# A change to a kernel

A Trainium2 kernel in raw Bass. Each change is traced through the code before it is run; then its result is given, and at the end why.

## The inputs

From the reference program:

~~~python
D_MODEL = 1024
BATCH = 1
SEQ = 256
DEPTH = 1
DEC_BATCH = 8
DEC_SEQ = 4
PAST_LEN = 2048
PAGE_SIZE = 128
D_MIX = D_MODEL
W_RWKV = D_MIX // 2
N_R = 64
H_R = W_RWKV // N_R
LORA_W = D_MODEL // 16
LORA_A = D_MODEL // 16
LORA_G = D_MODEL // 8
R_PROJ = 3 * W_RWKV + LORA_W + LORA_A + LORA_G
GN_EPS = 64e-5
W_GDN = D_MIX - W_RWKV
D_G = 128
H_G = W_GDN // D_G
GDN_CONV_DIM = 3 * W_GDN
CONV_W = 4
G_PROJ = GDN_CONV_DIM + W_GDN + 2 * H_G
P_TOT = R_PROJ + G_PROJ
GDN_CHUNK = 64
N_MEM = 256
H_X = 4
D_X = D_MODEL // H_X
N_EXPERTS = 32
TOP_K = 4
D_FF = D_MODEL
SWIGLU_LIMIT = 7.0
SWIGLU_ALPHA = 1.702
MOE_BLOCK = 128
RMS_EPS = 1e-6
kernel_name = 'hymba_rwkv7_gdn_memx_moe_step'
F32 = jnp.float32
~~~

The reference program's inputs, by name, type and shape:

~~~text
x_prompt: float32 [1, 256, 1024]
x_sample: float32 [8, 4, 1024]
mem_prompt: float32 [1, 256, 1024]
state_rwkv: float32 [1, 8, 8, 64, 64]
state_rwkv_shift: float32 [1, 8, 1792]
state_gdn: float32 [1, 8, 4, 128, 128]
state_gdn_conv: float32 [1, 8, 3, 1536]
cache_mem_k: float32 [1, 8, 256, 4, 256]
cache_mem_v: float32 [1, 8, 256, 4, 256]
norm_mix: float32 [1, 1024]
w_in: float32 [1, 1024, 3848]
mu_shift: float32 [1, 1792]
w0: float32 [1, 512]
w2_decay: float32 [1, 64, 512]
a0: float32 [1, 512]
a2_iclr: float32 [1, 64, 512]
g2_gate: float32 [1, 128, 512]
k_k: float32 [1, 512]
k_a: float32 [1, 512]
r_k: float32 [1, 8, 64]
lnx_w: float32 [1, 512]
lnx_b: float32 [1, 512]
conv_w: float32 [1, 4, 1536]
a_log: float32 [1, 4]
dt_bias: float32 [1, 4]
gdn_norm_w: float32 [1, 128]
w_out: float32 [1, 1024, 1024]
norm_cross: float32 [1, 1024]
norm_mem: float32 [1, 1024]
wq_x: float32 [1, 1024, 1024]
wk_x: float32 [1, 1024, 1024]
wv_x: float32 [1, 1024, 1024]
wo_x: float32 [1, 1024, 1024]
norm_ffn: float32 [1, 1024]
router_w: float32 [1, 1024, 32]
router_b: float32 [1, 32]
w1_e: float32 [1, 32, 1024, 2048]
b1_e: float32 [1, 32, 2048]
w2_e: float32 [1, 32, 1024, 1024]
b2_e: float32 [1, 32, 1024]
final_norm: float32 [1024]
~~~

## The kernel

This version passes the check below. Parts that the changes do not touch are left out, as marked.

~~~python
from contextlib import ExitStack
import concourse.bass as bass
from concourse import mybir
F32 = mybir.dt.float32
I32 = mybir.dt.int32
ALU = mybir.AluOpType
ACT = mybir.ActivationFunctionType
AXX = mybir.AxisListType.X
P = 128
D = 1024
KC = D // P
TP, NB, TS = 256, 8, 4
NS = NB * TS
T = TP + NS
TILES = [(0, P), (P, P), (TP, NS)]
HR, NR = 8, 64
HG, DG = 4, 128
PAIRS = HR * NR // P
# ... lines 19 to 29 left out
NM = 256
HX, DX = 4, 256
NE, TOPK = 32, 4
# ... lines 33 to 40 left out
        self.sem, self.n = sem, 0
# ... lines 42 to 45 left out
    def step(self, eng, ins):
        self.inc(ins)
        eng.wait_ge(self.sem, self.n)
# ... lines 49 to 65 left out
        def sb(st, name, shape, dt=F32, side="left"):
            return st.enter_context(nc.sbuf_tensor(name, shape, dt, side=side))
        ps = outer.enter_context(nc.psum_tensor("ps", [P, 8, 512], F32))
        ident = sb(outer, "ident", [P, P])
        ones = sb(outer, "ones", [P, P])
        x = sb(outer, "x", [P, 3, D])
        g8 = sb(outer, "g8", [P, 4, KC])
        stat = sb(outer, "stat", [P, 3, 4])
# ... lines 74 to 78 left out
                turned = sem("turned")
# ... lines 80 to 125 left out
        self.nc, self.a, self.outer, self.sb = nc, a, outer, sb
    def start(self):
        sem = semaphores(self.nc, self.outer, "ah")
# ... lines 129 to 141 left out
    st = ExitStack()
# ... lines 143 to 146 left out
        m.kvb, m.stat = kvb, stat
# ... lines 148 to 159 left out
    m.stri = sb(st, "stri", [P, P])
# ... lines 161 to 169 left out
    m.gate = sb(st, "gate", [P, PAIRS, T])
# ... lines 171 to 193 left out
        sem = semaphores(nc, states, "st")
# ... lines 195 to 210 left out
        self.kind, self.i, self.group, self.at, self.n = kind, i, group, at, n
# ... lines 212 to 215 left out
        at = 0
# ... lines 217 to 230 left out
        sem = semaphores(nc, st, "in")
        lvl, tri, tr64, tr4, stri, head64, blk4, bm4 = m.lvl, m.tri, m.tr64, m.tr4, m.stri, m.head64, m.blk4, m.bm4
        vec, sc, xm = m.vec, m.sc, m.xm
        hT = m.yT
# ... lines 235 to 238 left out
        row, shr, cvr = rc[0:1 + NB, 0:R_PROJ], rc[0:NB, 0:R_PROJ], rc[0:NB * NJ, R_PROJ:]
        memx = rc[:, 0:2 * D].rearrange("p (i d) -> p i d", i=2)
        junk = m.hTm[:, :, :].rearrange("p c n -> p (c n)").rearrange("p (i n) -> p i n", i=2)
        stat = m.stat
# ... lines 243 to 321 left out
        pairs = range(PAIRS)
# ... lines 323 to 326 left out
        turned, turned_ok = sem("turned"), sem("turned_ok")
# ... lines 328 to 332 left out
        rows_t, moved, stored = sem("rows_t"), sem("moved"), sem("stored")
        bt, x_ok, ex, ln, gs, gc, gm_ok, egc = (sem(n) for n in ("bt", "x", "ex", "ln", "gs", "gc", "gm", "egc"))
# ... lines 335 to 908 left out
def over(ap, n, at=1):
    v = ap.unsqueeze(at)
    shape = list(v.shape)
    shape[at] = n
    return v.broadcast_to(shape)
def invert(nc, sb, ps, ident, m, name, flats, groups):
    with ExitStack() as st:
        sem = semaphores(nc, st, name)
# ... lines 917 to 937 left out
        bank = {q: i % 8 for i, q in enumerate(order)}
# ... lines 939 to 1004 left out
        self.nc, self.ident, self.ps, self.hTm, self.kT, self.vtm = nc, ident, ps, hTm, kT, vtm
# ... lines 1006 to 1008 left out
        self.summed, self.kept = sem("kv_sum"), sem("kv_kept")
        self.stored = [sem(f"kv_out{j}") for j in range(2)]
# ... lines 1011 to 1053 left out
def sample_step(nc, a, out, sb, ps, ident, ones, m):
    with ExitStack() as st:
        sem = semaphores(nc, st, "sa")
# ... lines 1057 to 1086 left out
        turned, kept, picked = sem("turned"), [sem("kept_v"), sem("kept_a")], sem("picked")
        r_ok, r0_ok, zg_ok, vm_ok, small, ug_ok, un_ok, ym, um_ok, ugm_ok = (
            sem(n) for n in ("r", "r0", "zg", "vm", "small", "ug", "un", "ym", "um", "ugm"))
        upd, upd_ok, gst, faded, gst_ok, back, back_ok = (
            sem(n) for n in ("upd", "upd_ok", "gst", "faded", "gst_ok", "back", "back_ok"))
        dch = Count(sem("dve"))
        with nc.Block() as block:
# ... lines 1094 to 1129 left out
            def _(pe):
# ... lines 1131 to 1185 left out
                for j in range(2):
                    for e in range(NB):
                        for h in range(HG):
                            at = 256 * e + NS * (HG * j + h)
# ... lines 1190 to 1331 left out
            def _(act):
                act.wait_ge(dd, 1)
                nc.scalar.activation(dt[:, :], dt[:, :], ACT.Exp).then_inc(de, 1)
# ... lines 1335 to 1356 left out
def prompt_chunks(nc, out, sb, ps, ident, ones, m):
    with ExitStack() as st:
        sem = semaphores(nc, st, "pc")
# ... lines 1360 to 1373 left out
        with ExitStack() as s1:
# ... lines 1375 to 1386 left out
            with nc.Block() as block:
# ... lines 1388 to 1438 left out
                def _(dve):
                    for q in by_dve:
# ... lines 1441 to 1460 left out
                        else:
                            u = PAIRS * q[1]
                            dst = mb if q[0] == "mb" else mk
                            nc.vector.tensor_tensor(dst[:, u:u + PAIRS], b.rearrange("p (u j t) -> p u j t", u=PAIRS, j=2),
                                                    over(m.tr64h[:, :, :], PAIRS), ALU.mult).then_inc(v_done, 1)
                @block.scalar
                def _(act):
                    def turn(q):
# ... lines 1469 to 1477 left out
                        if q[0] in ("bt", "at"):
                            dst = be_tm if q[0] == "bt" else ka_tm
# ... lines 1480 to 1484 left out
                    for i in range(2):
                        nc.scalar.activation(dt[:, 4 * i:4 * i + 4], dt[:, 4 * i:4 * i + 4], ACT.Exp).then_inc(de, 1)
# ... lines 1487 to 1622 left out
        turned, kept, stored = (sem(n) for n in ("turned2", "kept", "stored"))
        with nc.Block() as block:
# ... lines 1625 to 1636 left out
            def _(sp):
                sp.dma_start(out[4][0, 0].rearrange("h k v -> k h v"), ss[:, :, :]).then_inc(stored, 16)
                sp.wait_ge(kept, 1)
                sp.dma_start(out[2][0, 0].rearrange("(q h) v k -> (h v) q k", h=2), rr[:, :, :]).then_inc(stored, 16)
                sp.wait_ge(stored, 32)
# ... lines 1642 to 1645 left out
def read_out(nc, sb, ps, ident, eps, m, ahead):
    with ExitStack() as st:
        sem = semaphores(nc, st, "ro")
# ... lines 1649 to 1652 left out
        zeroed, v_ok, root, spread, turned, kept = (sem(n) for n in ("zeroed", "var", "root", "spread", "turned", "kept"))
# ... lines 1654 to 1657 left out
        with nc.Block() as block:
# ... lines 1659 to 1669 left out
            def _(act):
                act.wait_ge(v_ok, 1)
                nc.scalar.activation(mom[:, 2, :], mom[:, 1, :], ACT.Sqrt, bias=eps[:, 1:2], scale=1.0 / NR).then_inc(
# ... lines 1673 to 1679 left out
            def _(dve):
# ... lines 1681 to 1691 left out
                nc.vector.tensor_tensor(y[:, 0:16, :], y[:, 0:16, :], over(mom[:, 2, 0:16], NR, 2), ALU.mult).then_inc(
# ... lines 1693 to 1700 left out
                nc.vector.tensor_tensor(g[:, :, :], g[:, :, :], over(mom[:, 3, 0:9], DG, 2), ALU.mult).then_inc(gok, 1)
# ... lines 1702 to 1751 left out
def project_add(nc, sb, ps, ident, x, yT, wt, w_in, name, load):
    with ExitStack() as st:
        sem = semaphores(nc, st, name)
        summed, part_ok = sem("summed"), sem("part_ok")
        part = sb(st, f"{name}_p", [P, DX])
        tiles = [(i, half) for half in range(2) for i in range(2)]
        with nc.Block() as block:
# ... lines 1759 to 1762 left out
            def _(pe):
                def prompt(k):
                    i, half = tiles[k]
                    pe.wait_ge(w_in[half], 16)
# ... lines 1767 to 1770 left out
                    ins.then_inc(summed, 1)
                for k in range(3):
                    prompt(k)
                for c in range(KC):
                    for j in range(4):
                        ins = nc.tensor.matmul(ps[NS * j:NS * j + NS, 4, 0:DX], yT[:, c, TP:T],
                                               wt[:, c, DX * j:DX * j + DX], start=(c == 0), stop=(c == KC - 1),
                                               tile_position=(0, NS * j))
                ins.then_inc(summed, 1)
# ... lines 1780 to 1784 left out
                ins.then_inc(summed, 1)
            @block.scalar
            def _(act):
                act.wait_ge(summed, 4)
                nc.scalar.copy(part[:, :], ps[:, 4, 0:DX]).then_inc(part_ok, 1)
            @block.vector
            def _(dve):
                for k, (i, half) in enumerate(tiles):
                    dve.wait_ge(summed, k + 1 + (k == 3))
                    v = x[:, i, 512 * half:512 * half + 512]
                    nc.vector.tensor_tensor(v, v, ps[:, k, :], ALU.add)
                dve.wait_ge(summed, 6)
                v = x[:NS, 2, :].rearrange("p (h d) -> p h d", h=2)
                nc.vector.tensor_tensor(v, v, ps[:NS, 5:7, :], ALU.add)
def attention(nc, a, out, ahead, sb, ps, ident, ones, x, g8, stat, eps, norm_stage, kT, vtm):
    with ExitStack() as st:
        sem = semaphores(nc, st, "at")
        h_tm = sb(st, "ah_tm", [P, 3, D])
        hT = sb(st, "ahT", [P, KC, T])
# ... lines 1804 to 1812 left out
        with ExitStack() as s1:
            sem = semaphores(nc, s1, "q")
            summed = sem("q_sum")
            with nc.Block() as block:
# ... lines 1817 to 1823 left out
                def _(pe):
                    pe.wait_ge(ahead.wq_in, 16)
                    for n in range(KC):
# ... lines 1827 to 1829 left out
                        ins.then_inc(summed, 1)
                @block.scalar
                def _(act):
                    for n in range(KC):
                        act.wait_ge(summed, n + 1)
# ... lines 1835 to 1838 left out
def prompt_attention(nc, sb, ps, ident, qT, kT, v, oT):
    with ExitStack() as st:
        sem = semaphores(nc, st, "pa")
# ... lines 1842 to 1844 left out
        s_done, mx_ok, e_ok, n_ok, turned, t_ok, o_done, d = (
            sem(n) for n in ("scores", "max", "exp", "norm", "turned", "t_ok", "o_done", "chain"))
        ch = Count(d)
        with nc.Block() as block:
# ... lines 1849 to 1873 left out
            def _(dve):
# ... lines 1875 to 1878 left out
                for h in range(HX):
                    dve.wait_ge(e_ok, 2 * h + 2)
                    ch.step(dve, nc.vector.reciprocal(mx[:, 2, 2 * h:2 * h + 2], mx[:, 1, 2 * h:2 * h + 2]))
                    nc.vector.tensor_tensor(pr[:, 2 * h:2 * h + 2, :], pr[:, 2 * h:2 * h + 2, :],
                                            over(mx[:, 2, 2 * h:2 * h + 2], NM, 2), ALU.mult).then_inc(n_ok, 1)
# ... lines 1884 to 1887 left out
            def _(act):
                for u in range(8):
                    act.wait_ge(mx_ok, u // 2 + 1)
                    nc.scalar.activation(pr[:, u, :], ps[:, u // 2, NM * (u % 2):NM * (u % 2) + NM], ACT.Exp,
                                         bias=mx[:, 0, u:u + 1], accum_out=mx[:, 1, u:u + 1]).then_inc(e_ok, 1)
# ... lines 1893 to 1898 left out
        sem = semaphores(nc, st, "ca")
# ... lines 1900 to 1915 left out
def sample_attention(nc, sb, ps, ident, qT, oT, cache):
    with ExitStack() as st:
        sem = semaphores(nc, st, "sx")
# ... lines 1919 to 1925 left out
        zeroed, q_ok, turned, kt_v, kt_a, s_done, mx_ok, e_ok, p_ok, pt_done, pm_ok, o_done, o_ok, ot_done = (
            sem(n) for n in ("zeroed", "q_ok", "turned", "kt_v", "kt_a", "s_done", "mx_ok", "e_ok", "p_ok", "pt_done",
                             "pm_ok", "o_done", "o_ok", "ot_done"))
        ch = Count(sem("chain"))
        with nc.Block() as block:
# ... lines 1931 to 1947 left out
            def _(pe):
                def scores(b):
                    pe.wait_ge(kt_v, 2 * b + 2)
                    pe.wait_ge(kt_a, 2 * b + 2)
                    for dc in range(2):
                        for h in range(HX):
                            n, r = 2 * h + dc, slice(NS * h, NS * h + NS)
                            ins = nc.tensor.matmul(ps[r, 0, 0:NM], qm[:, n, b, :], kbT[:, b % 2, n, :],
                                                   start=(b == 0 and dc == 0), stop=(b == NB - 1 and dc == 1),
                                                   tile_position=(0, NS * h))
# ... lines 1958 to 1979 left out
                for b in range(NB):
                    pe.wait_ge(v_in[b % NV], 16 * (b // NV + 1))
                    for mt in range(2):
                        for h in range(HX):
                            r = slice(NS * h, NS * h + NS)
                            ins = nc.tensor.matmul(ps[r, 2, 0:DX], pm[:, mt, b, r], cache.v[b % NV][:, mt, DX * h:DX * h + DX],
                                                   start=(b == 0 and mt == 0), stop=(b == NB - 1 and mt == 1),
                                                   tile_position=(0, NS * h))
# ... lines 1988 to 2023 left out
            def _(act):
# ... lines 2025 to 2027 left out
                nc.scalar.activation(pr[:, :], ps[:, 0, 0:NM], ACT.Exp, bias=mx[:, 0:1], accum_out=mx[:, 1:2]).then_inc(
                    e_ok, 1)
                act.wait_ge(o_done, NB)
                nc.scalar.copy(os_[:, :], ps[:, 2, 0:DX]).then_inc(o_ok, 1)
CAP = 64
# ... lines 2033 to 2041 left out
def experts(nc, a, out, ahead, sb, ps, ident, ones, x, g8, stat, eps, norm_stage):
    with ExitStack() as st:
        sem = semaphores(nc, st, "mo")
# ... lines 2045 to 2051 left out
        code = sb(st, "code", [P, 3, NE])
        gate = sb(st, "gate_e", [P, 3, NE])
        tab = sb(st, "tab", [1, LIST + 2], I32)
# ... lines 2055 to 2061 stand in the diff
            for h in range(2):
                sp.dma_start(w2[:, h].unsqueeze(1), w2_d[h][:, 0:1]).then_inc(w2_in[h], 16)
# ... lines 2064 to 2071 stand in the diff
        off = sb(st, "off", [P, 2, 3])
        xe = sb(st, "xe", [P, 512])
        xeT = sb(st, "xeT", [P, 2, HK, CAP])
# ... lines 2075 to 2078 left out
        b1_in = [sem(f"b1_in{s}") for s in range(2)]
        w1_half, w2_half = sem("w1_half"), sem("w2_half")
        w1_done, cmb_done, gath_done, xt_done, gt_done, at_done, w2_done = (
            sem(n) for n in ("w1_done", "cmb_done", "gath_done", "xt_done", "gt_done", "at_done", "w2_done"))
# ... lines 2083 to 2092 stand in the diff
        with nc.Block() as block:
# ... lines 2094 to 2100 stand in the diff
                    e = expert(k)
                    for h in range(2):
                        sp.wait_ge((w2_half, w2_done)[h], k)
                        sp.dma_start(w2[:, h].unsqueeze(1), w2_d[h][:, e]).then_inc(w2_in[h], 16)
                more = sp.value_load(tab[0:1, LIST:LIST + 1], min_val=NE // 2 - 1, max_val=LIST // 2 - 2)
                for s in range(2):
                    load_b1(slice(s, s + 1), s)
                with sp.Fori(0, more) as i:
                    for s in range(2):
                        k = 2 * i + s
                        e = expert(k + 2)
                        for h in range(2):
                            sp.wait_ge((w1_half, w1_done)[h], k + 1)
                            sp.dma_start(w1[s][h].unsqueeze(1), w1_d[h][:, e]).then_inc(w1_in[s][h], 16)
                            if h == 0:
                                load_b1(e, s)
                        load_w2(k + 1)
# ... lines 2118 to 2128 stand in the diff
                nc.gpsimd.memset(y[:, :], 0.0).then_inc(y_ok, 1)
                nc.gpsimd.memset(gT[:, 0:2, :], 0.0).then_inc(gt_ok, 1)
                zero_dead(nc, st)
            @block.tensor
            def _(pe):
                def gather():
                    for i, (t0, n) in enumerate(TILES):
                        for half in range(2):
                            ins = nc.tensor.matmul(ps[CAP * half:CAP * half + CAP, 3, :], sel[:n, i, :],
                                                   h_tm[:n, i, 512 * half:512 * half + 512], start=(i == 0),
                                                   stop=(i == 2))
                    ins.then_inc(gath_done, 1)
                def turn_x():
                    for c in range(HK):
# ... lines 2143 to 2151 stand in the diff
                gather()
                pe.wait_ge(xe_ok, 1)
                turn_x()
                with pe.Fori(0, pairs) as j:
                    for s in range(2):
# ... lines 2157 to 2167 stand in the diff
                                for g in range(2):
                                    for half in range(2):
                                        c0 = D * g + 512 * half
                                        ins = nc.tensor.matmul(ps[CAP * half:CAP * half + CAP, g, :], xeT[:, h, c, :],
# ... lines 2172 to 2177 left out
                        pe.wait_ge(gt_ok, k + 1)
# ... lines 2179 to 2181 left out
                        pe.wait_ge(add_ok, 3 * k + 2)
# ... lines 2183 to 2186 left out
                        for c in range(HK):
                            ins = nc.tensor.transpose(ps[:, 5, P * c:P * c + P], hl[:, c::HK], ident[:])
# ... lines 2189 to 2197 stand in the diff
                        for h in range(2):
                            pe.wait_ge(w2_in[h], 16 * k + 16)
                            for c in range(HK):
                                for half in range(2):
                                    ins = nc.tensor.matmul(ps[CAP * half:CAP * half + CAP, 2, :], actT[:, c, h, :],
                                                           w2[:, h, c, 512 * half:512 * half + 512],
                                                           start=(h == 0 and c == 0), stop=(h == 1 and c == HK - 1))
                            if h == 0:
                                ins.then_inc(w2_half, 1)
                        ins.then_inc(w2_done, 1)
# ... lines 2208 to 2215 stand in the diff
                    nc.scalar.copy(xe[:, :], ps[:, 3, :]).then_inc(xe_ok, 1)
                pairs = count_of(act)
                act.wait_ge(gath_done, 1)
                take_x()
                with act.Fori(0, pairs) as j:
                    for s in range(2):
# ... lines 2222 to 2226 left out
                        act.wait_ge(at_done, k + 1)
                        nc.scalar.copy(th[:, :], ps[:, 5, :]).then_inc(at_ok, 1)
# ... lines 2229 to 2248 stand in the diff
                                            over(gfx[:, :, :].rearrange("p h c -> p c h"), CAP, 3),
                                            ALU.mult).then_inc(xT_ok, 1)
                def offset(w, e, k, steps):
                    nc.vector.tensor_scalar(off[:, w, :], code[:, :, e].rearrange("p i o -> p (i o)"), base[:, k], None,
# ... lines 2253 to 2265 stand in the diff
                offset(0, slice(0, 1), slice(0, 1), 1)
                select(0)
                weigh(slice(0, 1))
                dve.wait_ge(gath_done, 1)
                offset(1, slice(1, 2), slice(1, 2), 2)
# ... lines 2271 to 2273 left out
                with dve.Fori(0, pairs) as j:
                    for s in range(2):
# ... lines 2276 to 2279 left out
                        dve.wait_ge(cmb_done, 3 * k + 1)
# ... lines 2281 to 2287 left out
                        dve.wait_ge(cmb_done, 3 * k + 2)
                        add(1, 6)
                        dve.wait_ge(xt_done, k + 2)
                        turned_x()
# ... lines 2292 to 2316 stand in the diff
        rw = sb(st, "rw", [P, KC, NE])
        rb = sb(st, "rb", [P, NE])
        b2 = sb(st, "b2", [NE, D])
        lg = sb(st, "lg", [P, 3, NE])
        mask = sb(st, "mask", [P, 3, NE])
        onei = sb(st, "onei", [P, NE])
        top = sb(st, "top", [P, 3, 8])
        idx = sb(st, "idx", [P, 3, 8], mybir.dt.uint32)
# ... lines 2325 to 2336 stand in the diff
            def _(sp):
                sp.dma_start(rw[:, :, :], a["router_w"][0].rearrange("(p c) e -> p c e", c=KC)).then_inc(loaded, 16)
                sp.dma_start(rb[:, :], a["router_b"][0].partition_broadcast(P)).then_inc(loaded, 16)
                sp.dma_start(b2[:, :], a["b2_e"][0]).then_inc(loaded, 16)
# ... lines 2341 to 2344 left out
            def _(pool):
                def step(ins):
                    pool_c.step(pool, ins)
# ... lines 2348 to 2371 stand in the diff
                                           start=(j == 0), stop=(j == 2))
                for j, (t0, n) in enumerate(TILES):
                    ins = nc.tensor.transpose(ps[:NE, 7, t0:t0 + n], gate[:n, j, :], ident[:n, :n])
                ins.then_inc(turned, 1)
                pe.wait_ge(made, 2)
                nc.tensor.matmul(ps[:, 0, 0:1], stri[:], q[:, Q_OVER:Q_OVER + 1], start=True, stop=True)
                nc.tensor.matmul(ps[:, 0, 1:2], ones[:], q[:, Q_OVER:Q_OVER + 1], start=True, stop=True).then_inc(
                    turned, 1)
# ... lines 2380 to 2439 stand in the diff
                dve.wait_ge(turned, 2)
# ... lines 2441 to 2450 left out
                d.step(dve, nc.vector.tensor_scalar(q[:, 7:8], q[:, Q_POS + 1:Q_POS + 2], 0.5, NE / 2 + 0.25, ALU.mult,
                                                    ALU.add))
                nc.vector.tensor_copy(tab[0:1, LIST + 1:LIST + 2], q[0:1, 7:8])
                nc.vector.tensor_scalar(tab[0:1, LIST:LIST + 1], q[0:1, 7:8], 1.0, None, ALU.subtract)
                dve.wait_ge(turned, 3)
# ... lines 2456 to 2465 stand in the diff
        'norm_cross', 'norm_mem', 'wq_x', 'wk_x', 'wv_x', 'wo_x',
        'norm_ffn', 'router_w', 'router_b', 'w1_e', 'b1_e', 'w2_e', 'b2_e', 'final_norm']
_OUTS = [(1, TP, D), (NB, TS, D),
         (1, 1, HR, NR, NR), (1, 1, R_PROJ), (1, 1, HG, DG, DG), (1, 1, CW - 1, CONV),
         (1, 1, NM, HX, DX), (1, 1, NM, HX, DX),
# ... lines 2471 to 2477 left out
    arrays, ins, outs = {}, {}, []
# ... lines 2479 to 2481 left out
        ins[name] = nc.dram_tensor(f"in_{name}_dram", arr.shape, _mybir.dt.from_np(arr.dtype),
                                   kind="ExternalInput").ap()
# ... lines 2484 to 2488 left out
~~~

## The check

Each version is built for the chip and then run in the instruction-level simulator with its race detector on. The run must end, and the outputs must be finite and agree with the reference within bounds. A version can fail by a data race, a semaphore race, a deadlock, NaN or inf, wrong values, a read of memory that it has not written, or a refusal by the build. The simulator fills memory that was never written with NaN and refuses most reads of bytes that still belong to an earlier tile.

## Change 1, to the kernel above

~~~diff
--- before.py
+++ after.py
@@ -2055,7 +2055,8 @@
         base = sb(st, "base", [P, LIST])
         iota = sb(st, "iota", [P, CAP])
         gfx = sb(st, "gfx", [P, 2, HK])
-        pick = sb(st, "pick", [4, 4, CAP])
+        pick = sb(st, "pick", [P, 2, CAP])
+        xs = x[:, 2, 0:DX]
         w1_d, w2_d = w1_view(a), a["w2_e"][0].rearrange("e (h p c) n -> h p e c n", h=2, c=HK)
         def load_first(sp):
             load_w1(sp, a, ahead, 0)
@@ -2064,8 +2065,8 @@
             for h in range(2):
                 sp.dma_start(w1[1][h].unsqueeze(1), w1_d[h][:, 1:2]).then_inc(w1_in[1][h], 16)
         route(nc, a, st, sb, ps, ident, ones, x, g8, stat, eps, norm_stage, h_tm, code, gate, tab, base, iota, gfx,
-              pick, load_first)
-        b1 = sb(st, "b1", [4, 2, 512])
+              pick, xs, load_first)
+        b1 = sb(st, "b1", [CAP + 2, 2, 512])
         sel = sb(st, "sel", [P, 3, CAP])
         gsel = sb(st, "gsel", [P, 3, 2, CAP])
         gT = sb(st, "gT", [P, 3, P])
@@ -2083,10 +2084,13 @@
         th_ok, xe_ok, at_ok, y_ok = (sem(n) for n in ("th_ok", "xe_ok", "at_ok", "y_ok"))
         hg_ok, act_ok, add_ok, sel_ok, xT_ok, g_ok, gt_ok, chain = (
             sem(n) for n in ("hg_ok", "act_ok", "add_ok", "sel_ok", "xT_ok", "g_ok", "gt_ok", "chain"))
-        b1_d = a["b1_e"][0].rearrange("e (r n) -> r e n", n=512)
+        b1_d = a["b1_e"][0].rearrange("e (g r n) -> g r e n", g=2, n=512)
         fy, gf = h_tm, w1[1][1][:, 0, 0:D]
         gf_in, normed, stored, squared, rooted = (sem(n) for n in ("gf_in", "normed", "stored", "squared", "rooted"))
-        inverted = sem("inverted")
+        inverted, xs_ok, added, back = (sem(n) for n in ("inverted", "xs_ok", "added", "back"))
+        xb = ps[:NS, 2:4, :].rearrange("p h d -> p (h d)")
+        whole = {0: x[:, 0, :], 1: x[:, 1, :], 2: xb}
+        ends = (0, 2, 1)
         last_bank = (6, 4, 0)
         def count_of(eng):
             return eng.value_load(tab[0:1, LIST + 1:LIST + 2], min_val=NE // 2, max_val=LIST // 2 - 1)
@@ -2094,7 +2098,8 @@
             @block.sync
             def _(sp):
                 def load_b1(e, s):
-                    sp.dma_start(b1[:, s].unsqueeze(1), b1_d[:, e]).then_inc(b1_in[s], 16)
+                    for g in range(2):
+                        sp.dma_start(b1[CAP * g:CAP * g + 2, s].unsqueeze(1), b1_d[g][:, e]).then_inc(b1_in[s], 16)
                 def expert(k):
                     return bass.ds(sp.value_load(tab[0:1, bass.ds(k, 1)], min_val=0, max_val=NE - 1), 1)
                 def load_w2(k):
@@ -2118,11 +2123,11 @@
                 load_w2(2 * more + 1)
                 sp.wait_ge(w1_done, 2 * more + 2)
                 sp.dma_start(gf, a["final_norm"].partition_broadcast(P)).then_inc(gf_in, 16)
-                for i in range(2):
-                    sp.wait_ge(normed, i + 1)
-                    sp.dma_start(out[0][0].rearrange("(i p) d -> i p d", p=P)[i], fy[:, i, :]).then_inc(stored, 16)
-                sp.wait_ge(normed, 3)
-                sp.dma_start(out[1].rearrange("b t d -> (b t) d"), fy[:NS, 2, :]).then_inc(stored, 16)
+                for at, i in enumerate(ends):
+                    sp.wait_ge(normed, at + 1)
+                    dst = (out[1].rearrange("b t d -> (b t) d") if i == 2 else
+                           out[0][0].rearrange("(i p) d -> i p d", p=P)[i])
+                    sp.dma_start(dst, fy[:TILES[i][1], i, :]).then_inc(stored, 16)
                 sp.wait_ge(stored, 48)
             @block.gpsimd
             def _(pool):
@@ -2143,9 +2148,16 @@
                         ins = nc.tensor.transpose(ps[:, 4, P * c:P * c + P], xe[:, c::HK], ident[:])
                     ins.then_inc(xt_done, 1)
                 def combine(i, b):
-                    for half in range(2):
-                        r = slice(CAP * half, CAP * half + CAP)
-                        ins = nc.tensor.matmul(ps[:, b + half, :], gT[r, i, :], y[r, :], start=True, stop=True)
+                    if i == 2:
+                        for j in (0, 2, 1, 3):
+                            r = slice(CAP * (j // 2), CAP * (j // 2) + CAP)
+                            ins = nc.tensor.matmul(ps[NS * j:NS * j + NS, b, 0:DX], gT[r, 2, NS * j:NS * j + NS],
+                                                   y[r, DX * (j % 2):DX * (j % 2) + DX], start=True, stop=True,
+                                                   tile_position=(CAP * (j // 2), NS * j))
+                    else:
+                        for half in range(2):
+                            r = slice(CAP * half, CAP * half + CAP)
+                            ins = nc.tensor.matmul(ps[:, b + half, :], gT[r, i, :], y[r, :], start=True, stop=True)
                     ins.then_inc(cmb_done, 1)
                 pairs = count_of(pe)
                 pe.wait_ge(sel_ok, 1)
@@ -2157,11 +2169,12 @@
                         k = 2 * j + s
                         pe.wait_ge(xT_ok, k + 1)
                         pe.wait_ge(add_ok, 3 * k + 1)
-                        pe.wait_ge(b1_in[s], 16 * j + 16)
-                        for half in range(2):
-                            for g in range(2):
-                                ins = nc.tensor.matmul(ps[CAP * half:CAP * half + CAP, g, :], pick[:, 2 * g + half, :],
-                                                       b1[:, s, :], start=True, stop=False)
+                        pe.wait_ge(b1_in[s], 32 * j + 32)
+                        for g in range(2):
+                            r = slice(CAP * g, CAP * g + 2)
+                            for half in range(2):
+                                ins = nc.tensor.matmul(ps[CAP * half:CAP * half + CAP, g, :], pick[r, half, :],
+                                                       b1[r, s, :], start=True, stop=False)
                         for h in range(2):
                             pe.wait_ge(w1_in[s][h], 16 * j + 16)
                             for c in range(HK):
@@ -2189,9 +2202,9 @@
                         ins.then_inc(at_done, 1)
                         combine(2, 0)
                         pe.wait_ge(g_ok, k + 1)
-                        for i, (t0, n) in enumerate(TILES):
-                            ins = nc.tensor.transpose(ps[:, 3, t0:t0 + n], gsel[:n, i].rearrange("p r t -> p (r t)"),
-                                                      ident[:n, :n])
+                        for i in range(3):
+                            ins = nc.tensor.transpose(ps[:, 3, P * i:P * i + P], gsel[:, i].rearrange("p r t -> p (r t)"),
+                                                      ident[:])
                         ins.then_inc(gt_done, 1)
                         pe.wait_ge(at_ok, k + 1)
                         actT = th[:, :].rearrange("p (c h t) -> p c h t", c=HK, h=2)
@@ -2208,8 +2221,14 @@
                 pe.wait_ge(y_ok, 2 * pairs + 1)
                 pe.wait_ge(gt_ok, 2 * pairs + 1)
                 pe.wait_ge(add_ok, 6 * pairs + 1)
-                for i in range(3):
+                for i in (0, 2, 1):
                     combine(i, last_bank[i])
+                pe.wait_ge(xs_ok, 1)
+                for j in range(4):
+                    r = slice(NS * j, NS * j + NS)
+                    ins = nc.tensor.matmul(ps[:NS, 2 + j // 2, DX * (j % 2):DX * (j % 2) + DX], ident[r, r], xs[r],
+                                           start=True, stop=True, tile_position=(NS * j, 0))
+                ins.then_inc(back, 1)
             @block.scalar
             def _(act):
                 def take_x():
@@ -2229,20 +2248,24 @@
                         act.wait_ge(w2_done, k + 1)
                         nc.scalar.activation(y[:, :], ps[:, 2, :], ACT.Copy, scale=0.5).then_inc(y_ok, 1)
                 nc.scalar.activation(stat[:, 0, 3:4], eps[:, 0:1], ACT.Sqrt)
-                for i, (_, n) in enumerate(TILES):
-                    act.wait_ge(add_ok, 6 * pairs + i + 2)
-                    nc.scalar.activation(fy[:n, i, :], x[:n, i, :], ACT.Square, accum_out=stat[:n, i, 0:1]).then_inc(
+                for at, i in enumerate(ends):
+                    n = TILES[i][1]
+                    if i == 2:
+                        act.wait_ge(back, 1)
+                    else:
+                        act.wait_ge(added, i + 1)
+                    nc.scalar.activation(fy[:n, i, :], whole[i], ACT.Square, accum_out=stat[:n, i, 0:1]).then_inc(
                         squared, 1)
-                    act.wait_ge(squared, i + 1)
+                    act.wait_ge(squared, at + 1)
                     nc.scalar.activation(stat[:n, i, 1:2], stat[:n, i, 0:1], ACT.Sqrt, bias=eps[:n, 0:1],
                                          scale=1.0 / D).then_inc(rooted, 1)
             @block.vector
             def _(dve):
                 ch = Count(chain)
-                def add(i, b):
-                    n = TILES[i][1]
-                    v = x[:n, i, :].rearrange("p (h d) -> p h d", h=2)
-                    nc.vector.tensor_tensor(v, v, ps[:n, b:b + 2, :], ALU.add).then_inc(add_ok, 1)
+                def add(i, b, done=None):
+                    v, w = ((xs, ps[:, b, 0:DX]) if i == 2 else
+                            (x[:, i, :].rearrange("p (h d) -> p h d", h=2), ps[:, b:b + 2, :]))
+                    nc.vector.tensor_tensor(v, v, w, ALU.add).then_inc(add_ok if done is None else done, 1)
                 def turned_x():
                     nc.vector.tensor_tensor(xeT[:, :, :, :].rearrange("p h c t -> p c h t"),
                                             ps[:, 4, :].rearrange("p (c h t) -> p c h t", c=HK, h=2),
@@ -2253,13 +2276,13 @@
                                             ALU.subtract).then_inc(chain, 1)
                     dve.wait_ge(chain, steps)
                 def select(w=1):
-                    for i, (_, n) in enumerate(TILES):
-                        ins = nc.vector.tensor_scalar(sel[:n, i, :], iota[:n, :], off[:n, w, i:i + 1], None, ALU.is_equal)
+                    for i in range(3):
+                        ins = nc.vector.tensor_scalar(sel[:, i, :], iota[:, :], off[:, w, i:i + 1], None, ALU.is_equal)
                     ins.then_inc(sel_ok, 1)
                 def weigh(e):
-                    for i, (_, n) in enumerate(TILES):
-                        ins = nc.vector.tensor_scalar(gsel[:n, i], over(iota[:n, :], 2), off[:n, 0, i:i + 1],
-                                                      gate[:n, i, e], ALU.is_equal, ALU.mult)
+                    for i in range(3):
+                        ins = nc.vector.tensor_scalar(gsel[:, i], over(iota[:, :], 2), off[:, 0, i:i + 1],
+                                                      gate[:, i, e], ALU.is_equal, ALU.mult)
                     ins.then_inc(g_ok, 1)
                 pairs = count_of(dve)
                 nc.vector.memset(gT[:, 2, :], 0.0).then_inc(add_ok, 1)
@@ -2292,25 +2315,26 @@
                         dve.wait_ge(cmb_done, 3 * k + 3)
                         add(2, 0)
                         dve.wait_ge(gt_done, k + 1)
-                        nc.vector.tensor_copy(gT[:, :, :].rearrange("p i t -> p (i t)")[:, 0:T], ps[:, 3, 0:T]).then_inc(gt_ok, 1)
+                        nc.vector.tensor_copy(gT[:, :, :].rearrange("p i t -> p (i t)"), ps[:, 3, 0:3 * P]).then_inc(gt_ok, 1)
                         e1 = bass.ds(dve.value_load(tab[0:1, bass.ds(k + 1, 1)], min_val=0, max_val=NE - 1), 1)
                         offset(0, e1, bass.ds(k + 1, 1), 3 * k + 4)
                         weigh(e1)
                         e2 = bass.ds(dve.value_load(tab[0:1, bass.ds(k + 2, 1)], min_val=0, max_val=NE - 1), 1)
                         offset(1, e2, bass.ds(k + 2, 1), 3 * k + 5)
                         select()
-                for i in range(3):
-                    dve.wait_ge(cmb_done, 6 * pairs + i + 1)
-                    add(i, last_bank[i])
+                for at, i in enumerate(ends):
+                    dve.wait_ge(cmb_done, 6 * pairs + at + 1)
+                    add(i, last_bank[i], xs_ok if i == 2 else added)
                 dve.wait_ge(gf_in, 16)
-                for i, (_, n) in enumerate(TILES):
-                    dve.wait_ge(rooted, i + 1)
+                for at, i in enumerate(ends):
+                    n = TILES[i][1]
+                    dve.wait_ge(rooted, at + 1)
                     nc.vector.reciprocal(stat[:n, i, 2:3], stat[:n, i, 1:2]).then_inc(inverted, 1)
-                    dve.wait_ge(inverted, i + 1)
-                    nc.vector.scalar_tensor_tensor(fy[:n, i, :], x[:n, i, :], stat[:n, i, 2:3], gf[:n, :], ALU.mult,
+                    dve.wait_ge(inverted, at + 1)
+                    nc.vector.scalar_tensor_tensor(fy[:n, i, :], whole[i], stat[:n, i, 2:3], gf[:n, :], ALU.mult,
                                                    ALU.mult).then_inc(normed, 1)
 def route(nc, a, outer, sb, ps, ident, ones, x, g8, stat, eps, norm_stage, h_tm, code, gate, tab, base, iota, gfx,
-          pick, load_first):
+          pick, xs, load_first):
     with ExitStack() as st:
         sem = semaphores(nc, st, "rt")
         hT = sb(st, "ehT", [P, KC, T])
@@ -2325,12 +2349,14 @@
         idf = sb(st, "idf", [P, 3, 8])
         sm = sb(st, "sm", [P, 3, 2])
         stri = sb(st, "estri", [P, P])
+        stri4 = sb(st, "estri4", [NS, 4, NS])
         gateT = sb(st, "gateT", [NE, T])
-        mrep = sb(st, "mrep", [P, 3, 4, NE])
+        mrep = hT[:, :, :].rearrange("p c t -> p (c t)")[:, 0:12 * NE].rearrange("p (i j e) -> p i j e", i=3, j=4)
         q = sb(st, "q", [P, 8])
         hit = sb(st, "hit", [P, 3, NE])
         Q_E, Q_OFF, Q_OVER, Q_POS = range(4)
         loaded, made, summed, moved, ex, turned = (sem(n) for n in ("in", "made", "sum", "moved", "exp", "turned"))
+        quarter = [slice(NS * j, NS * j + NS) for j in range(4)]
         pool_c, d = Count(sem("pool")), Count(sem("dve"))
         with nc.Block() as block:
             @block.sync
@@ -2348,24 +2374,29 @@
                 step(nc.gpsimd.iota(iota[:, :], [[1, CAP]], 0, 0, allow_small_or_imprecise_dtypes=True))
                 step(nc.gpsimd.memset(stri[:, :], 1.0))
                 step(nc.gpsimd.affine_select(stri[:], stri[:], [[1, P]], ALU.is_ge, 0.0, -1, -1))
-                step(nc.gpsimd.memset(pick[:, :, :], 1.0))
-                step(nc.gpsimd.affine_select(pick[:, :, :], pick[:, :, :], [[-1, 4], [0, CAP]], ALU.is_equal, 0.0, 0, 1))
+                step(nc.gpsimd.memset(stri4[:, :, :], 1.0))
+                step(nc.gpsimd.affine_select(stri4[:, :, :], stri4[:, :, :], [[0, 4], [1, NS]], ALU.is_ge, 0.0, -1, -1))
                 step(nc.gpsimd.iota(hit[:, 0, 0:4], [[-NE, 4]], 0, 1, allow_small_or_imprecise_dtypes=True))
         norm_stage("ffn", x, TILES, 3, hT, h_tm)
         with nc.Block() as block:
             @block.tensor
             def _(pe):
-                for i, (t0, n) in enumerate(TILES):
+                for i, (t0, n) in enumerate(TILES[:2]):
                     for c in range(KC):
                         ins = nc.tensor.matmul(ps[:n, i, 0:NE], hT[:, c, t0:t0 + n], rw[:, c, :], start=(c == 0),
                                                stop=(c == KC - 1))
                     ins.then_inc(summed, 1)
+                for c in range(KC):
+                    for j, r in enumerate(quarter):
+                        ins = nc.tensor.matmul(ps[r, 2, 0:NE], hT[:, c, TP:T], rw[:, c, :], start=(c == 0),
+                                               stop=(c == KC - 1), tile_position=(0, NS * j))
+                ins.then_inc(summed, 1)
                 pe.wait_ge(made, 1)
-                for i, (t0, n) in enumerate(TILES):
-                    for j in range(i + 1):
-                        m = TILES[j][1]
-                        lhs = ones[:m, :n] if j < i else stri[:n, :n]
-                        ins = nc.tensor.matmul(ps[:n, 3 + i, 0:NE], lhs, mask[:m, j, :], start=(j == 0), stop=(j == i))
+                for i in range(3):
+                    for j in range(i):
+                        nc.tensor.matmul(ps[:, 3 + i, 0:NE], ones[:, :], mask[:, j, :], start=(j == 0), stop=False)
+                    lhs, m = (stri4[:, :, :].rearrange("p j t -> p (j t)"), NS) if i == 2 else (stri[:, :], P)
+                    ins = nc.tensor.matmul(ps[:, 3 + i, 0:NE], lhs, mask[:m, i, :], start=(i == 0), stop=True)
                 for j in range(3):
                     m = TILES[j][1]
                     ins = nc.tensor.matmul(ps[:, 6, 0:1], mrep[:m, j].rearrange("p b e -> p (b e)"), ones[:m, 0:1],
@@ -2380,60 +2411,68 @@
                 pe.wait_ge(made, 3)
                 nc.tensor.matmul(ps[:, 1, 0:2 * NE], ones[:], hit[:, 1:3, :].rearrange("p j m -> p (j m)"), start=True,
                                  stop=True).then_inc(turned, 1)
-                for i, (t0, n) in enumerate(TILES):
+                for i, (t0, n) in enumerate(TILES[:2]):
                     for half in range(2):
                         ins = nc.tensor.matmul(ps[:n, 2 + 2 * i + half, :], gateT[:, t0:t0 + n],
                                                b2[:, 512 * half:512 * half + 512], start=True, stop=True)
                     ins.then_inc(turned, 1)
+                for j, r in enumerate(quarter):
+                    nc.tensor.matmul(ps[r, 6, 0:DX], ident[:NS, :NS], x[:NS, 2, DX * j:DX * j + DX], start=True,
+                                     stop=False, tile_position=(0, NS * j))
+                for j, r in enumerate(quarter):
+                    ins = nc.tensor.matmul(ps[r, 6, 0:DX], gateT[:, TP:T], b2[:, DX * j:DX * j + DX], start=False,
+                                           stop=True, tile_position=(0, NS * j))
+                ins.then_inc(turned, 1)
             @block.scalar
             def _(act):
-                for i, (_, n) in enumerate(TILES):
+                for i in range(3):
                     act.wait_ge(moved, i + 1)
-                    nc.scalar.activation(top[:n, i, 4:8], top[:n, i, 0:4], ACT.Exp, bias=sm[:n, i, 0:1],
-                                         accum_out=sm[:n, i, 1:2]).then_inc(ex, 1)
+                    nc.scalar.activation(top[:, i, 4:8], top[:, i, 0:4], ACT.Exp, bias=sm[:, i, 0:1],
+                                         accum_out=sm[:, i, 1:2]).then_inc(ex, 1)
             @block.vector
             def _(dve):
+                for half in range(2):
+                    r = slice(CAP * half, CAP * half + CAP)
+                    nc.vector.tensor_copy(pick[r, :, :], over(ident[r, CAP * half:CAP * half + 2], CAP, 2))
                 d.step(dve, nc.vector.tensor_scalar(hit[:, 1, 0:4], hit[:, 0, 0:4], 0.0, None, ALU.is_ge))
                 d.step(dve, nc.vector.tensor_reduce(q[:, Q_OFF:Q_OFF + 1], hit[:, 1, 0:4], AXX, ALU.add))
                 d.step(dve, nc.vector.scalar_tensor_tensor(q[:, Q_E:Q_E + 1], q[:, Q_OFF:Q_OFF + 1], -float(NE),
                                                            hit[:, 0, 0:1], ALU.mult, ALU.add))
                 d.step(dve, nc.vector.tensor_scalar(q[:, Q_E:Q_E + 1], q[:, Q_E:Q_E + 1], float(NE), None, ALU.add))
                 nc.vector.tensor_scalar(q[:, Q_OFF:Q_OFF + 1], q[:, Q_OFF:Q_OFF + 1], float(CAP), None, ALU.mult)
-                for i, (_, n) in enumerate(TILES):
+                for i in range(3):
                     dve.wait_ge(summed, i + 1)
-                    d.step(dve, nc.vector.tensor_tensor(lg[:n, i, :], ps[:n, i, 0:NE], rb[:n, :], ALU.add))
-                    d.step(dve, nc.vector.max(top[:n, i, :], lg[:n, i, :]))
-                    d.step(dve, nc.vector.max_index(idx[:n, i, :], top[:n, i, :], lg[:n, i, :]))
-                    nc.vector.tensor_copy(idf[:n, i, :], idx[:n, i, :])
-                    nc.vector.tensor_scalar(sm[:n, i, 0:1], top[:n, i, 0:1], -1.0, None, ALU.mult).then_inc(moved, 1)
+                    d.step(dve, nc.vector.tensor_tensor(lg[:, i, :], ps[:, i, 0:NE], rb[:, :], ALU.add))
+                    d.step(dve, nc.vector.max(top[:, i, :], lg[:, i, :]))
+                    d.step(dve, nc.vector.max_index(idx[:, i, :], top[:, i, :], lg[:, i, :]))
+                    nc.vector.tensor_copy(idf[:, i, :], idx[:, i, :])
+                    nc.vector.tensor_scalar(sm[:, i, 0:1], top[:, i, 0:1], -1.0, None, ALU.mult).then_inc(moved, 1)
                 dve.wait_ge(moved, 3)
-                for i, (_, n) in enumerate(TILES):
+                for i in range(3):
                     dve.wait_ge(ex, i + 1)
-                    d.step(dve, nc.vector.reciprocal(sm[:n, i, 1:2], sm[:n, i, 1:2]))
-                    d.step(dve, nc.vector.tensor_scalar(top[:n, i, 4:8], top[:n, i, 4:8], sm[:n, i, 1:2], None,
+                    d.step(dve, nc.vector.reciprocal(sm[:, i, 1:2], sm[:, i, 1:2]))
+                    d.step(dve, nc.vector.tensor_scalar(top[:, i, 4:8], top[:, i, 4:8], sm[:, i, 1:2], None,
                                                         ALU.mult))
                     for j in range(TOPK):
-                        one = mask[:n, i, :] if j == 0 else onei[:n, :]
-                        d.step(dve, nc.vector.tensor_scalar(one, iota[:n, 0:NE], idf[:n, i, j:j + 1], None,
+                        one = mask[:, i, :] if j == 0 else onei[:, :]
+                        d.step(dve, nc.vector.tensor_scalar(one, iota[:, 0:NE], idf[:, i, j:j + 1], None,
                                                             ALU.is_equal))
-                        g = top[:n, i, 4 + j:5 + j]
+                        g = top[:, i, 4 + j:5 + j]
                         if j == 0:
-                            ins = nc.vector.tensor_scalar(gate[:n, i, :], one, g, None, ALU.mult)
+                            ins = nc.vector.tensor_scalar(gate[:, i, :], one, g, None, ALU.mult)
                         else:
-                            nc.vector.tensor_tensor(mask[:n, i, :], mask[:n, i, :], one, ALU.add)
-                            ins = nc.vector.scalar_tensor_tensor(gate[:n, i, :], one, g, gate[:n, i, :], ALU.mult,
+                            nc.vector.tensor_tensor(mask[:, i, :], mask[:, i, :], one, ALU.add)
+                            ins = nc.vector.scalar_tensor_tensor(gate[:, i, :], one, g, gate[:, i, :], ALU.mult,
                                                                  ALU.add)
                         d.step(dve, ins)
-                    ins = nc.vector.tensor_copy(mrep[:n, i], over(mask[:n, i, :], 4))
+                    ins = nc.vector.tensor_copy(mrep[:, i], over(mask[:, i, :], 4))
                 ins.then_inc(made, 1)
                 dve.wait_ge(turned, 1)
-                d.step(dve, nc.vector.memset(code[:, :, :], -1.0))
-                for i, (_, n) in enumerate(TILES):
-                    ins = nc.vector.scalar_tensor_tensor(code[:n, i, :], ps[:n, 3 + i, 0:NE], 1.0, mask[:n, i, :],
+                for i in range(3):
+                    ins = nc.vector.scalar_tensor_tensor(code[:, i, :], ps[:, 3 + i, 0:NE], 1.0, mask[:, i, :],
                                                          ALU.add, ALU.mult)
                 d.step(dve, ins)
-                for i, (_, n) in enumerate(TILES):
-                    nc.vector.tensor_scalar(code[:n, i, :], code[:n, i, :], 1.0, None, ALU.subtract)
+                nc.vector.tensor_scalar(code[:, :, :], code[:, :, :], 1.0, None, ALU.subtract)
                 nc.vector.tensor_copy(gateT[:, :], ps[:NE, 7, 0:T])
                 nc.vector.tensor_tensor(q[:, Q_OVER:Q_OVER + 1], ps[:, 6, 0:1], q[:, Q_OFF:Q_OFF + 1],
                                         ALU.is_gt).then_inc(made, 1)
@@ -2456,10 +2495,12 @@
                 nc.vector.tensor_copy(tab[0:1, 0:NE], iota[0:1, 0:NE])
                 nc.vector.tensor_copy(tab[0:1, NE:LIST], ps[0:1, 1, 0:NE])
                 nc.vector.tensor_scalar(base[:, NE:LIST], ps[:, 1, NE:2 * NE], 5.0 * CAP, None, ALU.add)
-                for i, (_, n) in enumerate(TILES):
+                for i in range(2):
                     dve.wait_ge(turned, 4 + i)
-                    v = x[:n, i, :].rearrange("p (h d) -> p h d", h=2)
-                    nc.vector.tensor_tensor(v, v, ps[:n, 2 + 2 * i:4 + 2 * i, :], ALU.add)
+                    v = x[:, i, :].rearrange("p (h d) -> p h d", h=2)
+                    nc.vector.tensor_tensor(v, v, ps[:, 2 + 2 * i:4 + 2 * i, :], ALU.add)
+                dve.wait_ge(turned, 6)
+                nc.vector.tensor_copy(xs, ps[:, 6, 0:DX])
 _INS = ['x_prompt', 'x_sample', 'mem_prompt', 'state_rwkv', 'state_rwkv_shift', 'state_gdn', 'state_gdn_conv',
         'cache_mem_k', 'cache_mem_v', 'norm_mix', 'w_in', 'mu_shift', 'w0', 'w2_decay', 'a0', 'a2_iclr', 'g2_gate',
         'k_k', 'k_a', 'r_k', 'lnx_w', 'lnx_b', 'conv_w', 'a_log', 'dt_bias', 'gdn_norm_w', 'w_out',
~~~

### Trace

1. Hunks, in order.
- `pick` becomes `[P,2,CAP]`; `xs = x[:, 2, 0:DX]` is new; `route` takes `xs`; `b1` is `[66,2,512]`.
- `b1_d` is split by `g`; semaphores `xs_ok`, `added`, `back` are new; `xb` is PSUM banks 2 and 3, partitions 0 to 31; `whole`, `ends = (0,2,1)`.
- `load_b1` issues two DMAs; the final stores follow `ends`.
- `combine(2, b)` becomes four column tiles in one bank; bias matmuls read `pick[r, half]`, `b1[r, s]`; `gsel` transposes become full.
- PE tail: `combine` in order 0, 2, 1, then four matmuls into banks 2 and 3. ACT and DVE tails are reordered.
- `add`, `select`, `weigh` and the `gT` copy (384 columns) are widened.
- `route`: `stri4` is added, `mrep` aliases `hT`, sample logits are replicated in four quarters, `code` loses its memset, `pick` is built on DVE, and `xs` is built from bank 6.

2. Does `pick` select the right bias? DVE writes `pick[r]` from `ident[r, 64*half:64*half+2]`, broadcast to `[64,2,64]`. Row 0 is 1 in slot 0, row 1 in slot 1; rows 64 and 65 do the same for the second group. For `g=1, half=1`, operand rows 64..65 pick `b1[65]`, the `g=1, r=1` block of 512. The width 2·2·512 = 2048 matches. The write precedes the expert block, which is a separate Block, and `ident` is complete. Groups 0 and 1 use row tiles 0 and 64 and write banks 0 and 1, so they share no bank.

3. Are the `b1_in` counts right? Each load gives 32. At `j=0` PE waits 32, at `j=1` 64, generally `32*j + 32`. The next load into the slot follows `w1_half >= k + 1`, set after the bias matmuls on an in-order PE. The counts match, and the refill cannot satisfy an earlier wait.

4. Routing. Sample logits: K=128, M=32, `tile_position=(0, 32j)`, bank 2, each quarter starting its own quadrant. `summed` reaches 3 as before. All 128 partitions of `lg[:, 2]`, `top`, `sm`, `mask`, `gate` are now written, each quarter a copy.

5. Can `mrep` overwrite `hT` still being read? It takes flat columns 0..383 of 2304. DVE has passed `summed >= 3` before its first `mrep` copy, and no later PE instruction reads `hT`. Ordered. The expert totals still use `mrep[:m, j]` with m=32 for tile 2, so the replicas are not counted four times.

6. Prefix counts. For `i=2`: all-ones over mask 0 and 1 (K=128), then `stri4` as `[32,128]` over `mask[:32, 2]`. The pattern `t - p - 1 >= 0` repeats per quarter, so bank 5 is filled on 128 partitions. This makes the removed `code` memset unnecessary: all three `code[:, i]` are written. The step on the last write still precedes the subtraction.

7. Building `xs`. Four identity matmuls open quadrants of bank 6 with `start=True`; four bias matmuls accumulate. All have K=32 in row tile 0, and each start clears only its quadrant. Bank 6's old column was read before `made` 2; PE has passed `made` 3. `turned` goes 4, 5, 6, and DVE waits for 6 before overwriting `x[:, 2, 0:256]`, whose PE readers are then finished.

8. Expert loop. `gsel[:, 2]` is fully written, so the full transpose reads no stale rows; the copy fills all of `gT`. At k=0 the memsets supply zeros. `combine(2, 0)`: j=3 uses rows 64..127, `gT[..., 96:128]`, `y[..., 256:512]`, output partitions 96..127; this is feature 768 on, matching `xs`. `add_ok` is still 1 + 3 per expert, hence `6*pairs + 1` at the tail.

9. Row tiles in that combine: j=0 and j=2 use rows 0 and 64, both into bank 0. Their quadrants are 0 and 2. The Trainium skill's PSUM page quotes the vendor as barring different row tiles from one bank at once, while its measured collision is per bank and quadrant; here the quadrants are disjoint. On the measured granularity this is clear.

10. Tail counts. PE combines 0, 2, 1 into banks 6/7, 0, 4/5; DVE waits `6*pairs + 1, +2, +3` in the same order. `added` is 1 after tile 0 and 2 after tile 1; ACT waits `i + 1`. `xs_ok` follows the second add, and PE waits on it only after issuing all three combines, so no cycle arises.

11. Are banks 2 and 3 free for `back`? Bank 2's last reader is the `y` copy, covered by `y_ok >= 2*pairs + 1`. Bank 3's last reader is the `gT` copy, covered by `gt_ok`. Output j goes to bank `2 + j // 2`, column `256*(j % 2)`, restoring `[32,1024]`. ACT waits `back`; DVE follows through `rooted` 2. PSUM is legal for both, and the final DVE instruction has only one PSUM tensor input.

12. The four `back` matmuls have row tiles 0, 32, 64, 96 and column tile 0. j=0 and j=1 both write bank 2, quadrant 0; j=2 and j=3 both write bank 3, quadrant 0. No wait separates them. The Trainium skill's PSUM page reports exactly this kind of pair as a collision on silicon at four or more columns, and here there are 256. This is a real hardware exposure. The bytes are disjoint, and the matmuls are on one queue; the TensorE page says matmuls start and complete in program order. Whether an instruction-level simulator treats two same-engine writes as a conflict is not decided by any printed line. Values are right in program order: the second `start=True` clears bits, not data.

13. Final stores: `normed` 1, 2, 3 corresponds to tiles 0, 2, 1 in both DVE and SP, and `stored` reaches 48. Space: `stri4` adds 512 bytes per partition, `mrep` frees 1536 and `pick` frees 512.

14. Weighing: counts, initialised bytes, layouts and buffer reuse all close. The one open point is the row-tile overlap of step 12, which would show as B if the detector models concurrency inside TensorE. The riskiest new access otherwise is `xb`, closed by `act.wait_ge(back, 1)`. With disjoint bytes in one ordered queue, a pass is the likelier forecast, with B as the alternative.

Verdict before the run: it passes the check (chance of passing: 66 in 100).

### Result

The version failed with a data race.

~~~text
PsumBankConflict: PSUM bank conflict (core 0): PE WRITE(ps) and the earlier PE WRITE(ps) both use PSUM bank 2, partitions 0-31, and nothing orders them: the earlier instruction is PE instruction #5111 and engine PE is only synchronized with PE instructions through #5108. PSUM collision: two Tensor Engine matmuls from different row tiles (stationary operands at SBUF partitions 0 and 32, tiling mode 32x32) write the same PSUM bank quadrant (partitions 0-31 and 0-31) without ordering. The PE array runs different row tiles of one tiling mode concurrently; on trn2 this is NRT error 1004 (PSUM_COLLISION) at 4 or more fp32 columns per matmul and silently wrong sums at 1-2 columns.
Prior Instruction I-6216 :  PE Matmult wait:S[mo_xs_ok]>=1 out=[dt.float32@ps_set+1024:[[4096, 32], [1, 256]]] in=[dt.float32@x_set+2048:[[3072, 32], [1, 256]], dt.float32@ident_set:[[128, 32], [1, 32]]] start_tensor_calc=True stop_tensor_calc=True tile_size=(32, 32) tile_position=(0, 0) 
Current Instruction I-6217 :  PE Matmult out=[dt.float32@ps_set+1280:[[4096, 32], [1, 256]]] in=[dt.float32@x_set+100352:[[3072, 32], [1, 256]], dt.float32@ident_set+4128:[[128, 32], [1, 32]]] start_tensor_calc=True stop_tensor_calc=True tile_size=(32, 32) tile_position=(32, 0) 
~~~

## Trying a fix

Step 12 already found this: I-6216 and I-6217 are its j=0 and j=1 at row tiles 0 and 32, both writing bank 2, partitions 0-31; bank 3 repeats it. The repair can use one row tile; the whole of `xs` can be streamed through `ident[:, r]`.

~~~diff
--- before.py
+++ after.py
@@ -2227,6 +2227,6 @@
                 for j in range(4):
                     r = slice(NS * j, NS * j + NS)
-                    ins = nc.tensor.matmul(ps[:NS, 2 + j // 2, DX * (j % 2):DX * (j % 2) + DX], ident[r, r], xs[r],
-                                           start=True, stop=True, tile_position=(NS * j, 0))
+                    ins = nc.tensor.matmul(ps[:NS, 2 + j // 2, DX * (j % 2):DX * (j % 2) + DX], ident[:, r], xs,
+                                           start=True, stop=True)
                 ins.then_inc(back, 1)
             @block.scalar
~~~

Each matmul now spans K=128, so all four share row tile 0 and keep queue order. The 128 rows of `xs` are written and ordered by `xs_ok`; the extra products are exact zeros for finite values, and the output layout is unchanged. Counts and space stay as they were. `combine(2, b)` keeps its disjoint quadrants. The remaining risk is a fault in the final norm or stores, which the first run never reached. Chance of passing: 90 in 100.

The patched version passed the check.

The run confirms that the fault is gone and that the final norm and stores, not reached before, pass; the patched version was not run on a chip. The patch cures the fault: no two row tiles share a bank quadrant in these lines any more. It gives up the four 32-row tiles and their possible overlap, and a NaN or inf in one quarter of `xs` would now reach the others. The check asks for no other mending.

## Why change 1 failed

The rule is in the message and in the Trainium skill's PSUM page: different row tiles of one tiling mode run concurrently and must not write one bank quadrant together. Disjoint bytes do not help. Before the change the sample rows stayed in `x[:NS, 2]` and no matmul had to bring them back; `combine` sent its two row halves to separate banks, `b + half`.

A run on the chip would go wrong too: the PSUM page measured such pairs, with an error at four or more fp32 columns.

The trace in hindsight. Step 12 found the exact pair, bank and quadrant, and noted that "No wait separates them", but then weighed against it that the bytes are disjoint and that matmuls "start and complete in program order". Completion order does not keep two row tiles from writing at once, and the PSUM page says that software must synchronize them. The step rightly called the pair a real hardware exposure, but left open whether the simulator models it. Step 14 carried that into the forecast of a pass.

Step 9's distinction holds up: the patched version keeps `combine(2, b)`, whose j=0 and j=2 use row tiles 0 and 64 in one bank but in quadrants 0 and 2. The vendor's wording bars even that; the measured collision is per quadrant, and the simulator's pass does not settle the chip.

To carry over. When a change puts matmuls on different row tiles, by the start partitions of their operands, list bank and output quadrant for each matmul: two row tiles of one tiling mode that write one bank quadrant with nothing ordering them can collide, even on one queue and in disjoint columns.
